# A change to a kernel

A Trainium2 kernel in raw Bass. Each change is traced through the code before it is run; then its result is given, and at the end why.

## The inputs

From the reference program:

~~~python
D_MODEL = 1024
BATCH = 1
SEQ = 1024
DEPTH = 1
MIX_WIDTH = D_MODEL
POOL_WIDTH = MIX_WIDTH // 2
SGU_WIDTH = MIX_WIDTH - POOL_WIDTH
POOL_WINDOWS = (2, 4, 8, 16)
POOL_GROUPS = len(POOL_WINDOWS)
POOL_GROUP_DIM = POOL_WIDTH // POOL_GROUPS
SGU_CHUNK = 128
SGU_HEADS = 4
SGU_HEAD_DIM = SGU_WIDTH // SGU_HEADS
IN_PROJ_WIDTH = POOL_WIDTH + 2 * SGU_WIDTH
PEER_HEADS = 8
PEER_N_KEYS = 128
PEER_N_EXPERTS = PEER_N_KEYS * PEER_N_KEYS
PEER_D_KEY = 256
PEER_HALF = PEER_D_KEY // 2
PEER_TOPK = 16
PEER_TOKEN_BLOCK = 128
N_MOD = 6
EPS = 1e-6
kernel_name = "hybrid_pool_sgu_peer_adaln"
_drawn_inputs = setup_inputs
def setup_inputs(seed: int = 0) -> dict:
    key = jax.random.key(seed)
    ks = jax.random.split(key, 20)
    f = jnp.float32
    D = D_MODEL
    L = DEPTH
    nrm = lambda k, shape, s: jax.random.normal(k, shape, f) * s
    return {
        "x": nrm(ks[0], (BATCH, SEQ, D), 1.0),
        "c": nrm(ks[1], (BATCH, D), 1.0),
        "w_ada": nrm(ks[2], (L, D, N_MOD * D), 0.5 * D ** -0.5),
        "b_ada": nrm(ks[3], (L, N_MOD * D), 0.02),
        "g_norm1": 1.0 + nrm(ks[4], (L, D), 0.05),
        "w_in": nrm(ks[5], (L, D, IN_PROJ_WIDTH), D ** -0.5),
        "w_pool": nrm(ks[6], (L, POOL_GROUPS, POOL_GROUP_DIM, POOL_GROUP_DIM), POOL_GROUP_DIM ** -0.5),
        "pool_scale": 1.0 + nrm(ks[7], (L, POOL_WIDTH), 0.1),
        "sgu_ln_g": 1.0 + nrm(ks[8], (L, SGU_WIDTH), 0.05),
        "sgu_ln_b": nrm(ks[9], (L, SGU_WIDTH), 0.02),
        "w_spatial": nrm(ks[10], (L, SGU_HEADS, SGU_CHUNK, SGU_CHUNK), SGU_CHUNK ** -0.5),
        "b_spatial": 1.0 + nrm(ks[11], (L, SGU_HEADS, SGU_CHUNK), 0.05),
        "w_out": nrm(ks[12], (L, MIX_WIDTH, D), MIX_WIDTH ** -0.5),
        "g_norm2": 1.0 + nrm(ks[13], (L, D), 0.05),
        "w_query": nrm(ks[14], (L, D, PEER_HEADS * PEER_D_KEY), D ** -0.5),
        "sub_keys": nrm(ks[15], (L, PEER_HEADS, 2, PEER_N_KEYS, PEER_HALF), PEER_HALF ** -0.5),
        "expert_down": nrm(ks[16], (L, PEER_N_EXPERTS, D), D ** -0.5),
        "expert_up": nrm(ks[17], (L, PEER_N_EXPERTS, D), PEER_HEADS ** -0.5),
        "g_final": 1.0 + nrm(ks[18], (D,), 0.05),
    }
def setup_inputs(seed=0):
    import zlib
    import numpy as np
    out = dict(_drawn_inputs(seed))
    spreads = {}
    factors = {'g_norm1': 2.98,
     'pool_scale': 2.839,
     'sgu_ln_g': 6.421,
     'sgu_ln_b': 27.971,
     'b_spatial': 4.462,
     'g_norm2': 14.271}
    for name, (base, spread) in spreads.items():
        noise = np.random.default_rng([zlib.crc32(name.encode()), seed]).standard_normal(out[name].shape)
        drawn = base * np.exp(spread * noise) if base else spread * noise
        out[name] = __import__('jax').numpy.asarray(drawn.astype(out[name].dtype))
    for name, factor in factors.items():
        out[name] = (out[name] * factor).astype(out[name].dtype)
    return out
~~~

## The kernel

This version passes the check below. Parts that the changes do not touch are left out, as marked.

~~~python
from contextlib import ExitStack
import numpy as np
import concourse.bass as bass
from concourse import mybir
F32 = mybir.dt.float32
U32 = mybir.dt.uint32
BF16 = mybir.dt.bfloat16
ALU = mybir.AluOpType
ACT = mybir.ActivationFunctionType
AX_X = mybir.AxisListType.X
P = 128
D = 1024
SEQ = 1024
TILES = SEQ // P
KC = D // P
# ... lines 16 to 21 stand in the diff
SIDES = 2 * HEADS
KEYS = 128
TOPK = 16
SLOTS = HEADS * TOPK
EPS = 1e-6
LOWEST = -3.0e38
PAIR = 2
PAIRS = HEADS // PAIR
RING = 8
TURN = PAIR * TOPK
ROWS_STEP = 15
ROUTE_STEPS = 18
SCORE_SLOT = 4
COPY_SLOT = 5
ROUTE_SLOT = 6
EXP_SLOT = 18
GATE_SLOT = 22
ADA_STEPS = KC + 1
EARLY = 6
DIRECT = (1, 3)
SUMMED = (0, 2, 4, 5)
# ... lines 43 to 51 stand in the diff
def shape_constants():
    out = np.zeros((P, C_ALL), np.float32)
# ... lines 54 to 64 stand in the diff
    return out
def build(nc, x, c, w_ada, b_ada, g_norm1, w_in, w_pool, pool_scale, sgu_ln_g, sgu_ln_b, w_spatial_t,
          b_spatial, w_out, g_norm2, w_query_t, sub_keys_t, experts, g_final, constants, x1_dram, out):
    with ExitStack() as ctx:
        def sb(name, shape, dt=F32):
            return ctx.enter_context(nc.sbuf_tensor(name, shape, dt))
        def sem(name):
            return ctx.enter_context(nc.semaphore(name))
        region_a = sb("region_a", [P, 20 * 1024])
        w_in_sb = region_a[:, 0:KC * IN_WIDTH].rearrange("p (k n) -> p k n", k=KC)
        w_out_sb = region_a[:, KC * IN_WIDTH:KC * (IN_WIDTH + D)].rearrange("p (k n) -> p k n", k=KC)
        ring = region_a[:, 0:RING * 2 * D].rearrange("p (r n) -> p r n", r=RING)
        FIRST_SLOTS = 4
        assert FIRST_SLOTS * 2 * D <= KC * IN_WIDTH
        SPARE = RING * 2 * D
        h2_cur = region_a[:, SPARE:SPARE + D]
        squares = region_a[:, SPARE + D:SPARE + 2 * D]
        x1_fin = region_a[:, SPARE + 2 * D:SPARE + 3 * D]
        y = region_a[:, SPARE + 3 * D:SPARE + 4 * D]
        region_b = sb("region_b", [P, 16 * 1024])
        key_map = region_b[:, :].rearrange("p (q k n) -> p q k n", q=PAIRS, k=KC)
        QUARTER = KC * HALF
        ada_stage = [part.rearrange("p (k n) -> p k n", k=KC) for part in (
            region_b[:, QUARTER:2 * QUARTER], region_b[:, 0:QUARTER],
            region_a[:, KC * IN_WIDTH:KC * IN_WIDTH + QUARTER],
            region_a[:, KC * IN_WIDTH + QUARTER:KC * IN_WIDTH + 2 * QUARTER])]
        at = [2 * QUARTER]
        def temp(n):
            at[0] += n
            assert at[0] <= PAIRS * QUARTER
            return region_b[:, at[0] - n:at[0]]
# ... lines 96 to 104 stand in the diff
        vn = temp(HALF)
        u_t = temp(HALF)
        pooled_t = temp(HALF)
        gated = temp(HALF)
        mod = sb("mod", [P, N_MOD, D])
        mod_rows = mod[:, :, :].rearrange("p m d -> p (m d)")
        SHIFT1, SCALE1, GATE1, SHIFT2, SCALE2, GATE2 = range(N_MOD)
        gf = sb("gf", [P, D])
# ... lines 113 to 121 stand in the diff
        small_w = sb("small_w", [P, 4 * HALF])
        w_pool_sb = small_w[:, 0:HALF]
        w_sp_t = small_w[:, HALF:2 * HALF]
        b_sp = small_w[:, 2 * HALF:3 * HALF]
        ln_g = small_w[:, 3 * HALF:4 * HALF]
        ln_b = sb("ln_b", [P, HALF])
        p_scale = sb("p_scale", [P, GROUPS])
        c_cols = sb("c_cols", [P, KC])
        c_act = sb("c_act", [P, KC])
        x1_next = sb("x1_next", [P, D])
        h2_next = sb("h2_next", [P, D])
        h2_t = sb("h2_t", [P, KC, P])
        ones = h2_t[:, 0, :]
        ada_sum = [h2_t[:, 1:5, :].rearrange("p k t -> p (k t)"),
                   mixed_t[:, 0:4, :].rearrange("p k t -> p (k t)")]
# ... lines 137 to 142 stand in the diff
                self.score = wide[:, 0:HALF].rearrange("p (b k) -> p b k", **by_side)
                self.cand = wide[:, HALF:2 * HALF].rearrange("p (h k) -> p h k", **by_head)
                self.cand2 = wide[:, 2 * HALF:3 * HALF].rearrange("p (h k) -> p h k", **by_head)
                self.score2 = wide[:, 2 * HALF:3 * HALF].rearrange("p (b k) -> p b k", **by_side)
                self.top_s, self.top_f = (tops[:, i * 4 * TOPK:(i + 1) * 4 * TOPK].rearrange("p (b k) -> p b k", b=4)
                                          for i in range(2))
                self.sel_f, self.found = (chosen[:, i * 2 * TURN:(i + 1) * 2 * TURN].rearrange(
# ... lines 150 to 156 stand in the diff
                        early[:, 3 * P:3 * P + TURN], early[:, 3 * P + TURN:3 * P + 2 * TURN])
        gate = small_w[:, 3 * HALF + 2 * SLOTS:3 * HALF + 3 * SLOTS]
        act_in, act_out, weight = (small_w[:, 3 * HALF + 3 * SLOTS + i * TURN:3 * HALF + 3 * SLOTS + (i + 1) * TURN]
                                   for i in range(3))
        top_i = sb("top_i", [P, 4, TOPK], U32)
        sel = sb("sel", [P, PAIR, TOPK], U32)
        sel_ab = sb("sel_ab", [P, 2, PAIR, TOPK], U32)
        expert_rows = sb("expert_rows", [P, SLOTS], U32)
        row_stage = [sb(f"row_stage{i}", [P, TOPK], U32) for i in range(PAIR)]
        stat = sb("stat", [P, 16])
        v_stats = sb("v_stats", [P, 6])
        v_mean_var = sb("v_mean_var", [P, 2])
        sums = sb("sums", [P, 2, PAIR])
        zero_bf = ln_b[:, 0:HALF // 2].bitcast(BF16)
# ... lines 171 to 177 stand in the diff
        ps_fold = [ps_v, ps_a, ps_y, ps_sgu]
        ps_h2 = banks[1]
        ps_score = banks[2][:, 0:HALF]
        ps_sum = banks[0]
        s_c = sem("c_loaded")
        s_const = sem("const_loaded")
        s_b_ada = sem("b_ada_loaded")
        s_g1 = sem("g_norm1_loaded")
# ... lines 186 to 201 left out
        s_init = sem("start_values_set")
        s_ssq1 = sem("ssq1_ready")
        s_norm1 = sem("norm1_steps")
        s_h = sem("h_ready")
        s_tr = sem("h_transposed")
        s_ht = sem("h_t_ready")
        s_v = sem("v_psum_ready")
        s_a = sem("a_psum_ready")
        s_u = sem("u_psum_ready")
        s_ln = sem("ln_steps")
# ... lines 212 to 219 stand in the diff
        s_gated = sem("gated_ready")
        s_mixed = sem("mixed_ready")
        s_o = sem("out_psum_ready")
        s_x1 = sem("x1_steps")
        s_x1_st = sem("x1_stored")
        s_x1_free = sem("x1_free")
        s_wq = [sem(f"w_query{q}_loaded") for q in range(PAIRS)]
        s_keys = [sem("keys01_loaded"), sem("keys23_loaded")]
# ... lines 228 to 237 left out
        s_route = sem("route_steps")
# ... lines 239 to 257 left out
        ada_v = w_ada.rearrange("l (p k) n -> (l p) k n", k=KC)
# ... lines 259 to 261 left out
        def apart(engine):
            engine.nop(nofuse=True)
        def mod_before(t):
            return 2 * N_MOD if isinstance(t, int) and t > TILES - 2 else EARLY + t
        @block.sync
        def _(sp):
            sp.sem_inc(s_x1_free, OPEN)
            sp.sem_inc(s_y_free, OPEN)
            sp.dma_start(c_cols[:, :], c.rearrange("b (p k) -> (b p) k", k=KC)).then_inc(s_c, 16)
# ... lines 271 to 283 left out
            sp.dma_start(const[:, :], constants).then_inc(s_const, 16)
            sp.dma_start(x_in, x_v[0]).then_inc(s_x_in, 16)
            sp.dma_start(g1[:, :], g_norm1.partition_broadcast(P)).then_inc(s_g1, 16)
            for n, col in enumerate((2 * HALF, 0, HALF)):
                sp.dma_start(w_in_sb[:, :, col:col + HALF], w_in_v[:, :, col:col + HALF]).then_inc(s_w_in[n], 16)
# ... lines 289 to 296 left out
            sp.dma_start(w_pool_sb.rearrange("p (g d) -> p g d", g=GROUPS),
# ... lines 298 to 302 left out
            def load_x_res(t):
                if not isinstance(t, int) or t >= 1:
# ... lines 305 to 309 left out
            def store_x1(t):
# ... lines 311 to 313 left out
                sp.sem_inc(s_x1_free, 1)
# ... lines 315 to 322 left out
            with sp.Fori(2, TILES - 1) as t:
                mixer_loads(t)
                load_ada_late(t)
                store_x1(t - 2)
            mixer_loads(TILES - 1)
            sp.wait_ge(s_scales, 1)
            sp.dma_start(x1_next[:, :], x1_dram[0]).then_inc(s_x1n, 16)
            sp.wait_ge(s_acc, ADA_STEPS * (2 * N_MOD - len(DIRECT)))
            load_w_query(1)
            store_x1(TILES - 3)
# ... lines 333 to 339 stand in the diff
            sp.wait_ge(s_o, OPEN + TILES)
            sp.dma_start(keys_t[1], sub_keys_t[:, SIDES // 2:SIDES, :]).then_inc(s_keys[1], 16)
            sp.wait_ge(s_x1, OPEN + 2 * TILES)
            load_w_query(3)
            sp.sem_inc(s_free, RING - FIRST_SLOTS)
            store_x1(TILES - 1)
            sp.wait_ge(s_fold, 2 * SIDES)
            sp.dma_start(gf[:, :], g_final.partition_broadcast(P)).then_inc(s_gf, 16)
            def expert_loads(t, last):
                if not last:
                    sp.wait_ge(s_x1f, t + 1)
                    sp.dma_start(x1_next[:, :], x1_dram[t + 1]).then_inc(s_x1n, 16)
                sp.wait_ge(s_fin, OPEN + 4 * (t + 1))
                sp.dma_start(out_v[t], y).then_inc(s_out, 16)
                sp.wait_ge(s_out, 16 * (t + 1))
                sp.sem_inc(s_y_free, 1)
            with sp.Fori(0, TILES - 1) as t:
                expert_loads(t, False)
# ... lines 358 to 372 stand in the diff
                    pool.wait_ge(s_route, OPEN + ROUTE_STEPS * turn + ROWS_STEP)
                    pool.wait_ge(s_free, turn * TURN + i * TOPK + 1)
                    apart(pool)
                    nc.gpsimd.tensor_copy(row_stage[i][:, :],
                                          expert_rows[:, bass.ds((q * PAIR + i) * TOPK, TOPK)]).then_inc(s_staged, 1)
                    pool.wait_ge(s_staged, turn * PAIR + i + 1)
                    for k in range(TOPK):
                        s = i * TOPK + k
                        pool.wait_ge(s_free, turn * TURN + s + 1)
                        apart(pool)
# ... lines 383 to 386 left out
            with pool.Fori(0, TILES) as t:
                with pool.Fori(0, PAIRS) as q:
                    gather_turn(t, q)
        @block.tensor
        def _(pe):
            pe.sem_inc(s_y, OPEN)
            pe.sem_inc(s_o, OPEN)
# ... lines 394 to 400 left out
            def direct(j, copied):
# ... lines 402 to 404 left out
                for k in range(KC):
# ... lines 406 to 419 left out
            def transposes(t):
                pe.wait_ge(s_h, t + 1)
                for k in range(KC):
                    last = nc.tensor.transpose(ps_wide[:, k * P:(k + 1) * P], h[:, k * P:(k + 1) * P], ident)
                    if k % 4 == 3:
                        last.then_inc(s_tr, 1)
            def projection(t):
                pe.wait_ge(s_ht, 2 * (t + 1))
                if isinstance(t, int) and t == 0:
                    pe.wait_ge(s_w_in[0], 16)
                for k in range(KC):
                    last = nc.tensor.matmul(ps_v, h_t[:, k, :], w_in_sb[:, k, 2 * HALF:3 * HALF],
                                            start=(k == 0), stop=(k == KC - 1))
# ... lines 433 to 441 stand in the diff
                for g in range(GROUPS):
                    for k in range(KC):
                        last = nc.tensor.matmul(ps_u[:, g * P:(g + 1) * P],
# ... lines 445 to 459 stand in the diff
                pe.wait_ge(s_ln, 6 * (t + 1))
                for g in range(GROUPS):
                    cols = slice(g * P, (g + 1) * P)
                    last = nc.tensor.matmul(ps_sgu[:, cols], vn[:, cols], w_sp_t[:, cols], start=True, stop=True)
                last.then_inc(s_sgu, 1)
            def mix_pooled(t):
                pe.wait_ge(s_pooled, t + 1)
                pe.wait_ge(s_mod, mod_before(t))
                for g in range(GROUPS):
                    cols = slice(g * P, (g + 1) * P)
                    last = nc.tensor.matmul(ps_y[:, cols], w_pool_sb[:, cols], pooled_t[:, cols], start=True, stop=True)
                last.then_inc(s_y, 1)
            def mix_out(t):
                for part in (0, 1):
                    pe.wait_ge(s_mixed, 2 * t + 1 + part)
                    for n in range(2):
                        for i in range(GROUPS):
                            k = (1 - part) * GROUPS + i
                            last = nc.tensor.matmul(ps_wide[:, n * HALF:(n + 1) * HALF], mixed_t[:, k, :],
                                                    w_out_sb[:, k, n * HALF:(n + 1) * HALF],
# ... lines 480 to 501 stand in the diff
            def mixer_iteration(t):
                pe.wait_ge(s_x1, OPEN + 2 * (t - 1))
                transposes(t)
                mix(t - 1)
                projection(t)
            with pe.Fori(2, TILES - 1) as t:
                mixer_iteration(t)
                spread_late(t)
            def fold_pair(q):
                pe.wait_ge(s_keys[q // 2], 16)
                pe.wait_ge(s_wq[q], 16)
                for half in range(8 * q, 8 * (q + 1)):
                    s, k0 = half // 2, half % 2 * (KC // 2)
# ... lines 515 to 518 left out
                    for k in range(k0, k0 + KC // 2):
# ... lines 520 to 523 left out
            def transposes2(t):
                pe.wait_ge(s_h2, t + 1)
                for k in range(KC):
# ... lines 527 to 529 left out
            def scores(t, q):
                pe.wait_ge(s_h2t, 2 * (t + 1))
                pe.wait_ge(s_score_sb, OPEN + t * PAIRS + q)
                for k in range(KC):
                    last = nc.tensor.matmul(ps_score, h2_t[:, k, :], key_map[:, bass.ds(q, 1), k, :].rearrange("p o n -> p (o n)"),
                                            start=(k == 0), stop=(k == KC - 1))
# ... lines 536 to 541 left out
            def add_expert(turn, s):
                pe.wait_ge(s_diag, turn * TURN + s + 1)
                for n in range(2):
                    last = nc.tensor.matmul(ps_sum[:, n * HALF:(n + 1) * HALF], diag[:, s % RING, :],
                                            ring[:, s % RING, D + n * HALF:D + (n + 1) * HALF],
                                            start=False, stop=False, skip_group_check=True)
                last.then_inc(s_free, 1)
            def expert_turn(t, q, t_next=None, q_next=None):
                for s in range(TURN):
# ... lines 551 to 553 left out
            def expert_tile(t, last):
                pe.wait_ge(s_fin, OPEN + 4 * t)
                clear_sums(False)
                with pe.Fori(0, PAIRS - 1) as q:
                    expert_turn(t, q, t, q + 1)
                if last:
                    expert_turn(t, PAIRS - 1)
                else:
                    transposes2(t + 1)
                    expert_turn(t, PAIRS - 1, t + 1, 0)
# ... lines 564 to 574 stand in the diff
            scores(0, 0)
            mix_out(TILES - 2)
# ... lines 577 to 583 stand in the diff
            mix_out(TILES - 1)
            for q in range(1, PAIRS):
                fold_pair(q)
            pe.wait_ge(s_map, 2 * SIDES)
            pe.wait_ge(s_zeroed, 1)
            pe.wait_ge(s_x1, OPEN + 2 * TILES)
            with pe.Fori(0, TILES - 1) as t:
                expert_tile(t, False)
            expert_tile(TILES - 1, True)
        @block.scalar
        def _(act):
            act.sem_inc(s_score_sb, OPEN)
            act.wait_ge(s_c, 16)
            nc.scalar.activation(c_act[:, :], c_cols[:, :], ACT.Silu).then_inc(s_cact, 1)
            def root(mean_sq, out_col, steps, base, scale):
                act.wait_ge(steps, base + 1)
                nc.scalar.activation(out_col, mean_sq, ACT.Sqrt, bias=eps, scale=scale).then_inc(steps, 1)
            def square1(t):
                act.wait_ge(s_x_in, 16 * (t + 1))
                act.wait_ge(s_tr, 2 * t)
                nc.scalar.activation(h, x_in, ACT.Square, accum_out=stat[:, 0:1]).then_inc(s_ssq1, 1)
                root(stat[:, 0:1], stat[:, 1:2], s_ssq1, 2 * t, 1.0 / D)
            def copy_h_t(t):
                for n in range(2):
                    act.wait_ge(s_tr, 2 * t + n + 1)
# ... lines 609 to 624 stand in the diff
            def copy_early(j, spread):
                act.wait_ge(s_ada_ps, spread)
                nc.scalar.copy(mod_rows[:, j * HALF:(j + 1) * HALF], ps_ada[j % 2]).then_inc(s_mod, 1)
            copy_early(0, 1)
            copy_early(1, 2)
            act.wait_ge(s_const, 16)
            square1(0)
            copy_early(3, 3)
            copy_early(2, 4)
            copy_h_t(0)
            square1(1)
# ... lines 636 to 642 stand in the diff
                act.wait_ge(s_x1n, 16 * (t + 1))
                if not isinstance(t, int) or t > 0:
                    act.wait_ge(s_h2c, t)
                nc.scalar.activation(h2_next[:, :], x1_next[:, :], ACT.Square,
                                     accum_out=stat[:, 4:5]).then_inc(s_ssq2, 1)
                root(stat[:, 4:5], stat[:, 5:6], s_ssq2, 2 * t, 1.0 / D)
            def copy_fold(q):
                for half in range(8 * q, 8 * (q + 1)):
                    s, k0 = half // 2, half % 2 * (KC // 2)
                    room = ps_fold_0[half % 2] if q == 0 else ps_fold[half % 4]
                    act.wait_ge(s_fold, half + 1)
                    nc.scalar.copy(key_map[:, q, k0:k0 + KC // 2, s % 4 * KEYS:(s % 4 + 1) * KEYS],
                                   room.rearrange("p (k n) -> p k n", k=KC // 2)).then_inc(s_map, 1)
            def copy_h2_t(t):
                for n in range(2):
                    act.wait_ge(s_tr2, 2 * t + n + 1)
                    nc.scalar.copy(h2_t[:, 4 * n:4 * n + 4, :].rearrange("p k t -> p (k t)"),
                                   ps_h2[:, n * HALF:(n + 1) * HALF]).then_inc(s_h2t, 1)
            def copy_score(t, q, use=usual):
# ... lines 662 to 664 left out
                nc.scalar.copy(use.score[:, :, :].rearrange("p b k -> p (b k)"), ps_score).then_inc(s_score_sb, 1)
            def expert_weight(turn, q, s):
                act.wait_ge(s_dots, turn * TURN + s + 1)
                nc.scalar.activation(act_out[:, s:s + 1], act_in[:, s:s + 1], ACT.Gelu).then_inc(s_gelu, 1)
                act.wait_ge(s_gelu, turn * TURN + s + 1)
                nc.scalar.mul(weight[:, s:s + 1], gate[:, bass.ds(q * TURN + s, 1)],
                              act_out[:, s:s + 1]).then_inc(s_weight, 1)
                act.wait_ge(s_weight, turn * TURN + s + 1)
                act.wait_ge(s_free, turn * TURN + s + 1)
                nc.scalar.mul(diag[:, s % RING, :], ident, weight[:, s:s + 1]).then_inc(s_diag, 1)
            def exp_logits(turn, use=usual):
                act.wait_ge(s_route, OPEN + ROUTE_STEPS * turn + 10)
                nc.scalar.activation(use.expd, use.logits, ACT.Exp).then_inc(s_exp, 1)
            def expert_turn(t, q, t_next=None, q_next=None):
                turn = t * PAIRS + q
                act.wait_ge(s_route, OPEN + ROUTE_STEPS * (turn + 1))
                for s in range(TURN):
# ... lines 682 to 686 left out
            def expert_tile(t, last):
                with act.Fori(0, PAIRS - 1) as q:
                    expert_turn(t, q, t, q + 1)
                if last:
                    expert_turn(t, PAIRS - 1)
                else:
                    square2(t + 1)
                    copy_h2_t(t + 1)
                    expert_turn(t, PAIRS - 1, t + 1, 0)
                act.wait_ge(s_fin, OPEN + 4 * t + 2)
# ... lines 697 to 703 stand in the diff
            act.wait_ge(s_ada_ps, 2 * N_MOD)
            copy_h2_t(0)
            act.wait_ge(s_norm1, 2 * TILES)
            act.wait_ge(s_tr, 2 * TILES)
# ... lines 708 to 714 stand in the diff
            with act.Fori(0, TILES - 1) as t:
                expert_tile(t, False)
            expert_tile(TILES - 1, True)
        @block.vector
        def _(dve):
            dve.sem_inc(s_x1, OPEN)
            dve.sem_inc(s_route, OPEN)
            dve.sem_inc(s_fin, OPEN)
            dve.wait_ge(s_cact, 1)
            nc.vector.memset(ones, 1.0).then_inc(s_ones, 1)
            nc.vector.tensor_copy(c_wide, c_act[:, :].unsqueeze(2).to_broadcast([P, KC, P])).then_inc(s_ones, 1)
            def sum_ada(stage, total, row, base):
                for k in range(KC):
                    if k == 0:
                        step = nc.vector.tensor_scalar(total, stage[:, k, :], c_act[:, k:k + 1], None, ALU.mult)
                    else:
                        dve.wait_ge(s_acc, base + k)
                        step = nc.vector.scalar_tensor_tensor(out=total, in0=stage[:, k, :], scalar=c_act[:, k:k + 1],
                                                              in1=total, op0=ALU.mult, op1=ALU.add)
                    step.then_inc(s_acc, 1)
                dve.wait_ge(s_acc, base + KC)
                dve.wait_ge(s_b_ada, 16)
                nc.vector.tensor_tensor(total[0:1, :], total[0:1, :], row, ALU.add).then_inc(s_acc, 1)
# ... lines 738 to 746 left out
            def sum_late(t):
                dve.wait_ge(s_ada_w[0], 16 * (2 + t))
                sum_ada(ada_stage[0], ada_sum[0], mod_rows[0:1, bass.ds((EARLY - 1 + t) * HALF, HALF)],
                        ADA_STEPS * (len(SUMMED) - 1 + t))
            def copy_late(t):
                dve.wait_ge(s_ada_ps, EARLY + t)
                apart(dve)
                nc.vector.tensor_copy(mod_rows[:, bass.ds((EARLY - 1 + t) * HALF, HALF)], ps_y).then_inc(s_mod, 1)
            def fold_gain(row, gain):
                nc.vector.scalar_tensor_tensor(out=mod[:, row, :], in0=mod[:, row, :], scalar=1.0,
                                               in1=gain, op0=ALU.add, op1=ALU.mult).then_inc(s_scales, 1)
# ... lines 758 to 762 left out
            def mask_w_spatial():
                dve.wait_ge(s_small, 64)
                w_sp_v = w_sp_t.rearrange("p (g t) -> p g t", g=GROUPS)
                nc.vector.tensor_tensor(w_sp_v, w_sp_v, tril_t.unsqueeze(1).to_broadcast([P, GROUPS, P]),
                                        ALU.mult).then_inc(s_masked, 1)
            def norm1(t):
# ... lines 769 to 771 left out
                nc.vector.scalar_tensor_tensor(out=h, in0=x_in, scalar=stat[:, 2:3], in1=mod[:, SCALE1, :],
                                               op0=ALU.mult, op1=ALU.mult).then_inc(s_norm1, 1)
                dve.wait_ge(s_norm1, 2 * t + 2)
                nc.vector.tensor_tensor(h, h, mod[:, SHIFT1, :], ALU.add).then_inc(s_h, 1)
            def layer_norm_v(t):
# ... lines 777 to 779 left out
                apart(dve)
                nc.vector.bn_aggr(v_mean_var[:, :], v_stats[:, :]).then_inc(s_ln, 1)
                dve.wait_ge(s_v_root, t + 1)
                nc.vector.reciprocal(stat[:, 13:14], stat[:, 12:13]).then_inc(s_ln, 1)
                dve.wait_ge(s_ln, 6 * t + 3)
                dve.wait_ge(s_sgu, t)
                nc.vector.tensor_scalar(vn, ps_v, v_mean_var[:, 0:1], stat[:, 13:14],
                                        ALU.subtract, ALU.mult).then_inc(s_ln, 1)
                dve.wait_ge(s_ln, 6 * t + 4)
# ... lines 789 to 794 stand in the diff
                dve.wait_ge(s_gated, t + 1)
                dve.wait_ge(s_u_sb, t + 1)
                dve.wait_ge(s_o, OPEN + t)
                nc.vector.tensor_tensor(mixed_t[:, GROUPS:KC, :].rearrange("p g t -> p (g t)"), gated, u_t,
                                        ALU.mult).then_inc(s_mixed, 1)
                dve.wait_ge(s_y, OPEN + t + 1)
                nc.vector.tensor_tensor(mixed_t[:, 0:GROUPS, :], ps_y.rearrange("p (g t) -> p g t", g=GROUPS),
                                        p_scale[:, :].unsqueeze(2).to_broadcast([P, GROUPS, P]),
                                        ALU.mult).then_inc(s_mixed, 1)
            def residual1(t):
                dve.wait_ge(s_o, OPEN + t + 1)
                dve.wait_ge(s_x1_free, OPEN + t)
                nc.vector.tensor_tensor(x1, ps_wide[:, :], mod[:, GATE1, :], ALU.mult).then_inc(s_x1, 1)
                dve.wait_ge(s_x1, OPEN + 2 * t + 1)
                dve.wait_ge(s_x_res, 16 * (t + 1))
                nc.vector.tensor_tensor(x1, x1, x_res, ALU.add).then_inc(s_x1, 1)
            dve.wait_ge(s_scales, 1)
            norm1(0)
            norm1(1)
            dve.wait_ge(s_ln_rows, 32)
# ... lines 815 to 820 stand in the diff
            copy_early(5)
            dve.wait_ge(s_mod, EARLY)
            with dve.Fori(1, TILES - 1) as t:
# ... lines 824 to 831 stand in the diff
                nc.vector.reciprocal(stat[:, 6:7], stat[:, 5:6]).then_inc(s_norm2, 1)
                dve.wait_ge(s_norm2, 2 * t + 1)
                nc.vector.scalar_tensor_tensor(out=h2_next[:, :], in0=x1_next[:, :], scalar=stat[:, 6:7],
                                               in1=mod[:, SCALE2, :], op0=ALU.mult, op1=ALU.mult).then_inc(s_norm2, 1)
                dve.wait_ge(s_norm2, 2 * t + 2)
                nc.vector.tensor_tensor(h2_next[:, :], h2_next[:, :], mod[:, SHIFT2, :], ALU.add).then_inc(s_h2, 1)
            def route_step(n, t, q, use=usual):
                exp_v = use.expd.rearrange("p (h k) -> p h k", h=PAIR)
                base = ROUTE_STEPS * (t * PAIRS + q)
                if n == 0:
                    dve.wait_ge(s_score_sb, OPEN + t * PAIRS + q + 1)
                    apart(dve)
# ... lines 844 to 847 left out
                dve.wait_ge(s_route, OPEN + base + n)
                if n in (1, 2, 3, 5, 6, 7, 8):
                    apart(dve)
# ... lines 851 to 860 left out
                elif n == 4:
                    nc.vector.tensor_copy(use.top_f[:, :, :], top_i[:, :, :])
                    s_v4 = use.top_s[:, :, :].rearrange("p (h e) k -> p h e k", e=2)
                    for i in range(PAIR):
                        last = nc.vector.tensor_tensor(
                            use.cand[:, i, :].rearrange("p (a b) -> p a b", a=TOPK),
                            s_v4[:, i, 0, :].unsqueeze(2).to_broadcast([P, TOPK, TOPK]),
                            s_v4[:, i, 1, :].unsqueeze(1).to_broadcast([P, TOPK, TOPK]), ALU.add)
# ... lines 869 to 881 left out
                elif n == 9:
                    nc.vector.tensor_single_scalar(sel_ab[:, 0, :, :], sel[:, :, :], 4, ALU.logical_shift_right)
                    nc.vector.tensor_single_scalar(sel_ab[:, 1, :, :], sel[:, :, :], TOPK - 1, ALU.bitwise_and)
                    last = nc.vector.tensor_tensor(
                        use.logits.rearrange("p (h k) -> p h k", h=PAIR),
                        use.best[:, :, :], use.best[:, :, 0:1].to_broadcast([P, PAIR, TOPK]), ALU.subtract)
                elif n == 10:
                    last = nc.vector.tensor_copy(use.sel_f[:, :, :, :], sel_ab[:, :, :, :])
                elif n == 11:
                    for i in range(PAIR):
                        for e, onehot in enumerate((use.cand, use.cand2)):
# ... lines 893 to 896 left out
                elif n == 12:
                    for i in range(PAIR):
                        for e, onehot in enumerate((use.cand, use.cand2)):
                            v = onehot[:, i, :].rearrange("p (k a) -> p k a", a=TOPK)
                            last = nc.vector.tensor_tensor(
                                v, v, use.top_f[:, 2 * i + e, :].unsqueeze(1).to_broadcast([P, TOPK, TOPK]), ALU.mult)
                elif n == 13:
                    for e, onehot in enumerate((use.cand, use.cand2)):
                        last = nc.vector.tensor_reduce(
                            use.found[:, e, :, :].rearrange("p h k -> p (h k)"),
                            onehot[:, :, :].rearrange("p h (k a) -> p (h k) a", a=TOPK), AX_X, ALU.add)
                elif n == ROWS_STEP - 1:
                    last = nc.vector.scalar_tensor_tensor(
                        out=expert_rows[:, bass.ds(q * TURN, TURN)],
                        in0=use.found[:, 0, :, :].rearrange("p h k -> p (h k)"), scalar=float(KEYS),
                        in1=use.found[:, 1, :, :].rearrange("p h k -> p (h k)"), op0=ALU.mult, op1=ALU.add)
                elif n == ROWS_STEP:
                    dve.wait_ge(s_exp, t * PAIRS + q + 1)
                    last = nc.vector.tensor_reduce(sums[:, 0, :], exp_v, AX_X, ALU.add)
                elif n == ROWS_STEP + 1:
                    last = nc.vector.reciprocal(sums[:, 1, :], sums[:, 0, :])
                else:
                    last = nc.vector.tensor_tensor(
                        gate[:, bass.ds(q * TURN, TURN)].rearrange("p (h k) -> p h k", h=PAIR), exp_v,
                        sums[:, 1, :].unsqueeze(2).to_broadcast([P, PAIR, TOPK]), ALU.mult)
                last.then_inc(s_route, 1)
            def dot(turn, s):
                dve.wait_ge(s_row[s % RING], 16 * (turn * (TURN // RING) + s // RING + 1))
                down = ring[:, s % RING, 0:D]
                nc.vector.tensor_tensor_reduce(down, down, h2_cur, 1.0, 0.0,
                                                      ALU.mult, ALU.add, act_in[:, s:s + 1]).then_inc(s_dots, 1)
            def take_h2(t):
                dve.wait_ge(s_tr2, 2 * (t + 1))
                if not isinstance(t, int) or t > 0:
                    dve.wait_ge(s_dots, t * SLOTS)
                nc.vector.tensor_copy(h2_cur, h2_next[:, :]).then_inc(s_h2c, 1)
            def take_x1(t):
                if not isinstance(t, int) or t > 0:
                    dve.wait_ge(s_fin, OPEN + 4 * t)
                nc.vector.tensor_copy(x1_fin, x1_next[:, :]).then_inc(s_x1f, 1)
            def finish(t):
                dve.wait_ge(s_sum, t + 1)
                dve.wait_ge(s_y_free, OPEN + t)
                nc.vector.tensor_tensor(y, ps_sum[:, :], mod[:, GATE2, :], ALU.mult).then_inc(s_fin, 1)
                dve.wait_ge(s_fin, OPEN + 4 * t + 1)
                dve.wait_ge(s_x1f, t + 1)
                nc.vector.tensor_tensor(y, y, x1_fin, ALU.add).then_inc(s_fin, 1)
# ... lines 944 to 947 left out
                nc.vector.scalar_tensor_tensor(out=y, in0=y, scalar=stat[:, 10:11], in1=gf[:, :],
                                               op0=ALU.mult, op1=ALU.mult).then_inc(s_fin, 2)
            def expert_turn(t, q, t_next=None, q_next=None):
                turn = t * PAIRS + q
                dve.wait_ge(s_h2c, t + 1)
                for s in range(TURN):
# ... lines 954 to 960 left out
            def expert_tile(t, last):
                with dve.Fori(0, PAIRS - 1) as q:
# ... lines 963 to 976 left out
            dve.wait_ge(s_scales, 2)
            norm2(0)
            for n in range(ROWS_STEP):
                route_step(n, 0, 0, first)
            residual1(TILES - 2)
            layer_norm_v(TILES - 1)
            dve.wait_ge(s_ln, 6 * TILES)
# ... lines 984 to 989 stand in the diff
            take_x1(0)
            with dve.Fori(0, TILES - 1) as t:
                expert_tile(t, False)
            expert_tile(TILES - 1, True)
def kernel(x, c, w_ada, b_ada, g_norm1, w_in, w_pool, pool_scale, sgu_ln_g, sgu_ln_b, w_spatial, b_spatial,
           w_out, g_norm2, w_query, sub_keys, expert_down, expert_up, g_final):
    import concourse.bacc as bacc
    from concourse.bass_utils import run_bass_kernel_spmd
    rows = np.ascontiguousarray
    arrays = {
        "x": rows(x), "c": rows(c), "w_ada": rows(w_ada), "b_ada": rows(b_ada).reshape(-1),
        "g_norm1": rows(g_norm1).reshape(-1), "w_in": rows(w_in), "w_pool": rows(w_pool),
        "pool_scale": rows(np.asarray(pool_scale).reshape(GROUPS, P).T),
        "sgu_ln_g": rows(sgu_ln_g).reshape(-1), "sgu_ln_b": rows(sgu_ln_b).reshape(-1),
        "w_spatial_t": rows(np.transpose(np.asarray(w_spatial)[0], (2, 0, 1))).reshape(P, GROUPS * P),
        "b_spatial": rows(b_spatial).reshape(-1),
        "w_out": rows(w_out), "g_norm2": rows(g_norm2).reshape(-1),
        "w_query_t": rows(np.transpose(np.asarray(w_query)[0].reshape(KC, P, PAIRS, 4, P),
                                       (4, 2, 0, 3, 1))).reshape(P, PAIRS, KC, 4 * P),
        "sub_keys_t": rows(np.transpose(np.asarray(sub_keys)[0].reshape(SIDES, KEYS, P), (2, 0, 1))),
        "experts": np.concatenate([np.asarray(expert_down)[0], np.asarray(expert_up)[0]], axis=1),
# ... lines 1011 to 1015 left out
    x1_dram = nc.dram_tensor("x1_scratch", (TILES, P, D), F32).ap()
    out = nc.dram_tensor("out", (1, SEQ, D), F32, kind="ExternalOutput").ap()
# ... lines 1018 to 1020 left out
~~~

## The check

Each version is built for the chip and then run in the instruction-level simulator with its race detector on. The run must end, and the outputs must be finite and agree with the reference within bounds. A version can fail by a data race, a semaphore race, a deadlock, NaN or inf, wrong values, a read of memory that it has not written, or a refusal by the build. The simulator fills memory that was never written with NaN and refuses most reads of bytes that still belong to an earlier tile. The race detector takes semaphore waits and drains, with what follows from them, as order. Queue order serves between TensorE's matmuls and transposes, except in the row-tile case below; on another engine it does not order a compute instruction's write after an earlier compute instruction's read, whatever the distance. It also counts as data races, when nothing orders them, two engines on one PSUM bank and 32-partition quadrant, reads included; two matmuls from different row tiles of one tiling mode into one bank and quadrant; and two Pool instructions in which different Q7 cores both read or both write the same 16 partitions, the cores being counted from each operand's start partition. A wait on an engine's compute instruction covers its earlier compute instructions. Most reads of SBUF or PSUM bytes last written under another tensor's name are refused, padding included.

## Change 1, to the kernel above

~~~diff
--- before.py
+++ after.py
@@ -16,6 +16,7 @@
 HALF = 512
 POOL_WINDOWS = (2, 4, 8, 16)
 GROUPS = len(POOL_WINDOWS)
+HALO = max(POOL_WINDOWS)
 IN_WIDTH = 3 * HALF
 N_MOD = 6
 HEADS = 8
@@ -43,9 +44,7 @@
 OPEN = 1
 C_IDENT = 0
 C_FIRST = P
-C_BAND = C_FIRST + GROUPS * P
-C_PREV = C_BAND + GROUPS * P
-C_TRIL = C_PREV + GROUPS * P
+C_TRIL = C_FIRST + GROUPS * P
 C_IOTA = C_TRIL + P
 C_EPS = C_IOTA + TOPK
 C_ALL = C_EPS + 1
@@ -54,11 +53,7 @@
     out[:, C_IDENT:C_IDENT + P] = np.eye(P)
     s, t = np.arange(P)[:, None], np.arange(P)[None, :]
     for g, w in enumerate(POOL_WINDOWS):
-        near = (s <= t) & (s > t - w)
-        eye = (s == t).astype(np.float32)
-        out[:, C_FIRST + g * P:C_FIRST + (g + 1) * P] = near / np.minimum(t + 1.0, w) - eye
-        out[:, C_BAND + g * P:C_BAND + (g + 1) * P] = near / float(w) - eye
-        out[:, C_PREV + g * P:C_PREV + (g + 1) * P] = (s - P > t - w) / float(w)
+        out[:, C_FIRST + g * P:C_FIRST + (g + 1) * P] = 1.0 / np.minimum(t + 1.0, w)
     out[:, C_TRIL:C_TRIL + P] = s <= t
     out[:, C_IOTA:C_EPS] = np.arange(TOPK)
     out[:, C_EPS] = EPS
@@ -96,9 +91,9 @@
         x_in_and_h = temp(2 * D)
         x_in, h = x_in_and_h[:, 0:D], x_in_and_h[:, D:2 * D]
         h_t = temp(D).rearrange("p (k t) -> p k t", k=KC)
-        a_prev = temp(HALF)
-        a_cur = temp(HALF)
-        assert at[0] == 3 * QUARTER
+        a_t = temp(GROUPS * (HALO + P)).rearrange("p (g t) -> p g t", g=GROUPS)
+        assert at[0] <= 3 * QUARTER
+        at[0] = 3 * QUARTER
         x_res = temp(D)
         mixed_t = temp(D).rearrange("p (k t) -> p k t", k=KC)
         c_wide = x_res.rearrange("p (k n) -> p k n", k=KC)
@@ -113,9 +108,7 @@
         keys_t = [part.rearrange("p (s k) -> p s k", s=SIDES // 2) for part in (gf[:, :], y)]
         const = sb("const", [P, C_ALL])
         ident = const[:, C_IDENT:C_IDENT + P]
-        band_cur = const[:, C_FIRST:C_FIRST + GROUPS * P]
-        band_gen = const[:, C_BAND:C_BAND + GROUPS * P]
-        band_prev = const[:, C_PREV:C_PREV + GROUPS * P]
+        first_factors = const[:, C_FIRST:C_FIRST + GROUPS * P].rearrange("p (g t) -> p g t", g=GROUPS)
         tril_t = const[:, C_TRIL:C_TRIL + P]
         iota16 = const[:, C_IOTA:C_IOTA + TOPK]
         eps = const[:, C_EPS:C_EPS + 1]
@@ -137,6 +130,9 @@
         g1, g2 = x1_next, h2_next
         diag = sb("diag", [P, RING, P])
         x1 = diag[:, :, :].rearrange("p r t -> p (r t)")
+        window_sums = sb("window_sums", [P, (2 * GROUPS - 1) * (HALO + P)])
+        sums_2_8, sums_4_16 = (part.rearrange("p (g t) -> p g t", t=HALO + P) for part in (
+            window_sums[:, 0:GROUPS * (HALO + P)], window_sums[:, GROUPS * (HALO + P):]))
         class Routing:
             def __init__(self, wide, tops, chosen, best, logits, expd):
                 by_side, by_head = (dict(b=4), dict(h=PAIR))
@@ -150,7 +146,7 @@
                     "p (e h k) -> p e h k", e=2, h=PAIR) for i in range(2))
                 self.best = best[:, 0:TURN].rearrange("p (h k) -> p h k", h=PAIR)
                 self.logits, self.expd = logits, expd
-        usual = Routing(small_w, band_cur, band_gen, band_prev,
+        usual = Routing(small_w, window_sums[:, 0:P], window_sums[:, P:2 * P], window_sums[:, 2 * P:2 * P + TURN],
                         *(small_w[:, 3 * HALF + i * SLOTS:3 * HALF + i * SLOTS + TURN] for i in range(2)))
         early = x_in_and_h[:, 3 * HALF:4 * HALF]
         first = Routing(x_in_and_h, early[:, 0:P], early[:, P:2 * P], early[:, 2 * P:2 * P + TURN],
@@ -171,7 +167,7 @@
         banks = [ctx.enter_context(nc.psum_tensor(f"banks{i}", [P, D], F32)) for i in range(4)]
         ps_wide = banks[0]
         ps_v, ps_a = banks[1][:, 0:HALF], banks[1][:, HALF:D]
-        ps_u, ps_pool = banks[2][:, 0:HALF], banks[2][:, HALF:D]
+        ps_u = banks[2][:, 0:HALF]
         ps_y, ps_sgu = banks[3][:, 0:HALF], banks[3][:, HALF:D]
         ps_ada = [banks[3][:, 0:HALF], banks[3][:, HALF:D]]
         ps_fold_0 = [ps_wide[:, 0:HALF], ps_wide[:, HALF:D]]
@@ -212,8 +208,8 @@
         s_v_root = sem("v_root_ready")
         s_a_sb = sem("a_ready")
         s_u_sb = sem("u_t_ready")
-        s_pool = sem("pool_psum_ready")
-        s_turned = sem("pool_state_turned")
+        s_windows = sem("window_sum_steps")
+        s_halo = sem("halo_moved")
         s_pooled = sem("pooled_ready")
         s_y = sem("y_psum_ready")
         s_sgu = sem("sgu_psum_ready")
@@ -333,7 +329,7 @@
             load_x_res(TILES - 1)
             store_x1(TILES - 2)
             sp.wait_ge(s_u, TILES)
-            sp.wait_ge(s_pool, TILES)
+            sp.wait_ge(s_pooled, TILES)
             sp.sem_inc(s_free, FIRST_SLOTS)
             sp.wait_ge(s_route, OPEN + ROUTE_STEPS)
             load_w_query(2)
@@ -358,15 +354,7 @@
             expert_loads(TILES - 1, True)
         @block.gpsimd
         def _(pool):
-            pool.sem_inc(s_turned, OPEN)
-            nc.gpsimd.memset(a_prev, 0.0).then_inc(s_init, 1)
-            def turn_pool_state(t):
-                pool.wait_ge(s_pool, t + 1)
-                apart(pool)
-                nc.gpsimd.tensor_copy(a_prev, a_cur)
-                nc.gpsimd.tensor_copy(band_cur, band_gen).then_inc(s_turned, 1)
-            with pool.Fori(0, TILES - 1) as t:
-                turn_pool_state(t)
+            nc.gpsimd.memset(a_t[:, :, 0:HALO], 0.0).then_inc(s_init, 1)
             def gather_turn(t, q):
                 turn = t * PAIRS + q
                 for i in range(PAIR):
@@ -433,9 +421,13 @@
                 last.then_inc(s_v, 1)
                 if isinstance(t, int) and t == 0:
                     pe.wait_ge(s_w_in[1], 16)
-                for k in range(KC):
-                    last = nc.tensor.matmul(ps_a, h_t[:, k, :], w_in_sb[:, k, 0:HALF],
-                                            start=(k == 0), stop=(k == KC - 1))
+                if not isinstance(t, int) or t > 0:
+                    pe.wait_ge(s_a_sb, t)
+                for g in range(GROUPS):
+                    for k in range(KC):
+                        last = nc.tensor.matmul(ps_a[:, g * P:(g + 1) * P],
+                                                w_in_sb[:, k, g * P:(g + 1) * P], h_t[:, k, :],
+                                                start=(k == 0), stop=(k == KC - 1))
                 last.then_inc(s_a, 1)
                 if isinstance(t, int) and t == 0:
                     pe.wait_ge(s_w_in[2], 16)
@@ -445,15 +437,6 @@
                                                 w_in_sb[:, k, HALF + g * P:HALF + (g + 1) * P], h_t[:, k, :],
                                                 start=(k == 0), stop=(k == KC - 1))
                 last.then_inc(s_u, 1)
-            def mix_pool(t):
-                pe.wait_ge(s_a_sb, t + 1)
-                pe.wait_ge(s_turned, OPEN + t)
-                for g in range(GROUPS):
-                    cols = slice(g * P, (g + 1) * P)
-                    nc.tensor.matmul(ps_pool[:, cols], a_cur[:, cols], band_cur[:, cols], start=True, stop=False)
-                    last = nc.tensor.matmul(ps_pool[:, cols], a_prev[:, cols], band_prev[:, cols],
-                                            start=False, stop=True)
-                last.then_inc(s_pool, 1)
             def mix_spatial(t):
                 if isinstance(t, int) and t == 0:
                     pe.wait_ge(s_mod, EARLY)
@@ -480,22 +463,21 @@
                                                     start=(part == 0 and i == 0), stop=(part == 1 and i == GROUPS - 1))
                 last.then_inc(s_o, 1)
             def mix(t):
-                mix_pool(t)
                 mix_spatial(t)
                 mix_pooled(t)
+                pe.wait_ge(s_ht, 2 * (t + 2))
                 mix_out(t)
             transposes(0)
             projection(0)
             spread_early(4, 4)
             transposes(1)
-            pe.wait_ge(s_init, 1)
-            mix_pool(0)
             spread_early(5, 4)
             pe.wait_ge(s_masked, 1)
             mix_spatial(0)
             pe.wait_ge(s_small, 64)
             mix_pooled(0)
             pe.wait_ge(s_w_out, 16)
+            pe.wait_ge(s_ht, 4)
             mix_out(0)
             projection(1)
             spread_late(1)
@@ -564,11 +546,11 @@
                 clear_sums(True).then_inc(s_sum, 1)
             pe.wait_ge(s_x1, OPEN + 2 * (TILES - 2))
             transposes(TILES - 1)
-            mix_pool(TILES - 2)
             mix_spatial(TILES - 2)
             mix_pooled(TILES - 2)
             pe.wait_ge(s_ht, 2 * TILES)
             fold_pair(0)
+            pe.wait_ge(s_a_sb, TILES - 1)
             transposes2(0)
             pe.wait_ge(s_u_sb, TILES - 1)
             pe.wait_ge(s_map, 8)
@@ -577,7 +559,6 @@
             pe.wait_ge(s_h2t, 2)
             pe.wait_ge(s_score_sb, OPEN + 1)
             projection(TILES - 1)
-            mix_pool(TILES - 1)
             mix_spatial(TILES - 1)
             mix_pooled(TILES - 1)
             pe.wait_ge(s_x1, OPEN + 2 * (TILES - 1))
@@ -609,16 +590,13 @@
                     act.wait_ge(s_u, t)
                     nc.scalar.copy(h_t[:, 4 * n:4 * n + 4, :].rearrange("p k t -> p (k t)"),
                                    ps_wide[:, n * HALF:(n + 1) * HALF]).then_inc(s_ht, 1)
-            def copy_pooled(t):
-                act.wait_ge(s_pool, t + 1)
-                act.wait_ge(s_y, OPEN + t)
-                nc.scalar.copy(pooled_t, ps_pool).then_inc(s_pooled, 1)
             def copy_a_u(t):
                 act.wait_ge(s_ln, 6 * t + 2)
                 nc.scalar.activation(stat[:, 12:13], v_mean_var[:, 1:2], ACT.Sqrt, bias=eps).then_inc(s_v_root, 1)
                 act.wait_ge(s_a, t + 1)
-                act.wait_ge(s_turned, OPEN + t)
-                nc.scalar.copy(a_cur, ps_a).then_inc(s_a_sb, 1)
+                act.wait_ge(s_halo, t)
+                nc.scalar.copy(a_t[:, :, HALO:HALO + P],
+                               ps_a.rearrange("p (g t) -> p g t", g=GROUPS)).then_inc(s_a_sb, 1)
                 act.wait_ge(s_u, t + 1)
                 act.wait_ge(s_mixed, 2 * t)
                 nc.scalar.copy(u_t, ps_u).then_inc(s_u_sb, 1)
@@ -636,7 +614,6 @@
             copy_a_u(0)
             with act.Fori(1, TILES - 1) as t:
                 copy_h_t(t)
-                copy_pooled(t - 1)
                 square1(t + 1)
                 copy_a_u(t)
             def square2(t):
@@ -697,7 +674,6 @@
                 nc.scalar.activation(squares, y, ACT.Square, accum_out=stat[:, 8:9]).then_inc(s_ssq3, 1)
                 root(stat[:, 8:9], stat[:, 9:10], s_ssq3, 2 * t, 1.0 / D)
             copy_h_t(TILES - 1)
-            copy_pooled(TILES - 2)
             act.wait_ge(s_scales, 2)
             square2(0)
             copy_fold(0)
@@ -708,7 +684,6 @@
             copy_score(0, 0, first)
             copy_a_u(TILES - 1)
             exp_logits(0, first)
-            copy_pooled(TILES - 1)
             for q in range(1, PAIRS):
                 copy_fold(q)
             act.wait_ge(s_x1_free, OPEN + TILES)
@@ -789,6 +764,44 @@
                 nc.vector.tensor_tensor(vn, vn, ln_g, ALU.mult).then_inc(s_ln, 1)
                 dve.wait_ge(s_ln, 6 * t + 5)
                 nc.vector.tensor_tensor(vn, vn, ln_b[:, :], ALU.add).then_inc(s_ln, 1)
+            def pool_windows(t):
+                first_tile = isinstance(t, int) and t == 0
+                base = 4 * t if first_tile else 4 * t + 1
+                end = HALO + P
+                dve.wait_ge(s_a_sb, t + 1)
+                if first_tile:
+                    dve.wait_ge(s_init, 1)
+                else:
+                    dve.wait_ge(s_halo, t)
+                nc.vector.tensor_tensor(sums_2_8[:, :, 1:end], a_t[:, :, 1:end], a_t[:, :, 0:end - 1],
+                                        ALU.add).then_inc(s_windows, 1)
+                dve.wait_ge(s_windows, base + 1)
+                nc.vector.tensor_tensor(sums_4_16[:, :, 3:end], sums_2_8[:, 1:GROUPS, 3:end],
+                                        sums_2_8[:, 1:GROUPS, 1:end - 2], ALU.add).then_inc(s_windows, 1)
+                dve.wait_ge(s_windows, base + 2)
+                nc.vector.tensor_tensor(sums_2_8[:, 2:GROUPS, 7:end], sums_4_16[:, 1:GROUPS - 1, 7:end],
+                                        sums_4_16[:, 1:GROUPS - 1, 3:end - 4], ALU.add).then_inc(s_windows, 1)
+                dve.wait_ge(s_windows, base + 3)
+                nc.vector.tensor_tensor(sums_4_16[:, 2:3, 15:end], sums_2_8[:, 3:4, 15:end],
+                                        sums_2_8[:, 3:4, 7:end - 8], ALU.add).then_inc(s_windows, 1)
+                dve.wait_ge(s_windows, base + 4)
+                dve.wait_ge(s_y, OPEN + t)
+                pooled = pooled_t.rearrange("p (g t) -> p g t", g=GROUPS)
+                whole = [sums_2_8[:, 0, HALO:end], sums_4_16[:, 0, HALO:end],
+                         sums_2_8[:, 2, HALO:end], sums_4_16[:, 2, HALO:end]]
+                for g, w in enumerate(POOL_WINDOWS):
+                    if first_tile:
+                        last = nc.vector.tensor_tensor(pooled[:, g, :], whole[g], first_factors[:, g, :], ALU.mult)
+                    else:
+                        last = nc.vector.scalar_tensor_tensor(out=pooled[:, g, :], in0=whole[g], scalar=1.0 / w,
+                                                              in1=a_t[:, g, HALO:end],
+                                                              op0=ALU.mult, op1=ALU.subtract)
+                if first_tile:
+                    last.then_inc(s_windows, 1)
+                    dve.wait_ge(s_windows, 5)
+                    last = nc.vector.tensor_tensor(pooled, pooled, a_t[:, :, HALO:end], ALU.subtract)
+                last.then_inc(s_pooled, 1)
+                nc.vector.tensor_copy(a_t[:, :, 0:HALO], a_t[:, :, P:end]).then_inc(s_halo, 1)
             def mix(t):
                 dve.wait_ge(s_sgu, t + 1)
                 nc.vector.tensor_tensor(gated, ps_sgu, b_sp, ALU.add).then_inc(s_gated, 1)
@@ -815,6 +828,7 @@
             layer_norm_v(0)
             sum_early(4)
             dve.wait_ge(s_const, 16)
+            pool_windows(0)
             mask_w_spatial()
             sum_early(5)
             copy_early(4)
@@ -824,8 +838,9 @@
                 mix(t - 1)
                 norm1(t + 1)
                 residual1(t - 1)
+                sum_late(t)
                 layer_norm_v(t)
-                sum_late(t)
+                pool_windows(t)
                 copy_late(t)
             def norm2(t):
                 dve.wait_ge(s_ssq2, 2 * (t + 1))
@@ -984,6 +999,7 @@
             for n in range(ROWS_STEP, ROUTE_STEPS):
                 route_step(n, 0, 0, first)
             nc.vector.memset(ln_b[:, 0:HALF // 2], 0.0).then_inc(s_zeroed, 1)
+            pool_windows(TILES - 1)
             mix(TILES - 1)
             residual1(TILES - 1)
             take_h2(0)
~~~

### Trace

1. Hunks in order.
- Constants: HALO=16. Two band tables go, and C_FIRST now holds 1/min(t+1,w).
- region_b: a_prev and a_cur become a_t [4 x 144].
- window_sums (7*144 floats) is new and also serves `usual` Routing.
- ps_pool goes. s_pool and s_turned become s_windows and s_halo.
- SP waits s_pooled instead of s_pool before freeing slots and before load_w_query(2).
- Pool: only the halo memset stays.
- PE: ps_a is computed transposed behind s_a_sb. mix_pool goes, and s_ht waits precede mix_out. s_a_sb 7 precedes transposes2(0).
- ACT: copy_pooled goes; copy_a_u fills a_t behind s_halo.
- DVE: pool_windows is added at t=0, in the loop and at t=7. sum_late moves ahead of layer_norm_v.

2. Space and shapes. QUARTER=4096, and at[0] starts at 8192. x_in_and_h takes 2048, h_t 1024 and a_t 576, so at[0]=11840, under 12288. It is then set to 12288. a_t occupies floats 11264..11839 of region_b. window_sums adds 1008 floats and const loses 1024, so SBUF does not grow.

3. Window arithmetic. Step 1 writes columns 1..143 of four groups. Step 2 adds offset 2 into groups 1..3 from column 3. Step 3 adds offset 4 into groups 2 and 3 from column 7. Step 4 adds offset 8 for group 3 from column 15. The results at 16..143 are sums of 2, 4, 8 and 16 elements, all from written columns. Tile 0 multiplies by 1/min(t+1,w) and subtracts a; later tiles use 1/w. Both match the old bands. All operands are F32 in SBUF, which VectorE may read and write.

4. s_windows counts. Tile 0 makes 5 increments. Tile 1 has base 5 and waits 6, 7, 8 and 9; tile 7 has base 29. Each dependent step waits on its producer. The Trainium skill (VectorE page) says a same-engine read after write needs such a wait, and these are present. The tile-0 product is also covered, by `dve.wait_ge(s_windows, 5)`.

5. Halo. Tile 0 reads columns 0..15 after s_init 1. The copy of 128..143 into 0..15 follows the base+1 wait, so step 1 has finished reading its target. Before ACT writes a_t for tile t it waits s_halo t. That wait also covers the DVE reads of tile t-1, and DVE waits s_halo t before reading the halo. Closed between tiles.

6. PSUM. Could PE overwrite ps_a while ACT still reads it? For t>0 projection waits s_a_sb t, and transposes2(0), which writes banks[1], waits s_a_sb 7. Four start groups run one after another in one bank; each is complete before the next starts, so cleared bits lose nothing. Removing copy_pooled drops an indirect wait for the reads of ps_wide. `pe.wait_ge(s_ht, 2 * (t + 2))` restores it, with value 4 for mix_out(0) and the kept 2*TILES for tile 6.

7. The sum_late move. Could ada_sum[0] be overwritten while PE spreads it? copy_late(t-1) waits s_ada_ps EARLY+t-1, so spread_late(t-1) is done; ahead of t=1, copy_early(5) ends the early part. Its s_acc base is unaffected by the move.

8. Progress. At t=0, projection(0) precedes spread_early(4), and sum_early(4) precedes pool_windows(0), so no cycle forms. At t=3, PE needs s_pooled 3 and s_mod 8 from DVE trip 2. pool_windows(3) needs s_a_sb 4, which needs projection(3) and s_halo 3. At the end, pool_windows(7) needs s_a_sb 8 and s_y OPEN+7. The routing steps before it need exp_logits, which ACT issues after copy_a_u(7), itself needing only s_halo 7 and s_mixed 14. No cycle appears.

9. Reuse of window_sums by routing. Turn 1 writes follow mix(7), whose s_y OPEN+8 comes from a PE instruction behind s_pooled 8. That covers the window reads. Closed.

10. Reuse of a_t's bytes. key_map's quarter q=2 is floats 8192..12287, containing a_t. copy_fold(2) follows fold_pair(2), which PE issues after mix_out(7) and its wait s_mixed 16. mix(7) follows the halo copy on DVE, so that write is ordered.

11. Does the w_query load for pair 2 meet a_t earlier? The body of load_w_query is left out. Printed facts point to staging in quarter q, folded in place. key_map[:, q] is [KC, 512], exactly the shape of one w_query_t quarter. load_w_query(1) waits for the last ada sum, which frees quarter 1 (ada_stage[0]). load_w_query(3) waits s_x1 OPEN+16, which frees quarter 3's x_res and mixed_t. load_w_query(2) waits s_u 8 (h_t), formerly s_pool 8 (a_cur and a_prev), and s_route OPEN+18 (`first`, in x_in_and_h). Those are exactly quarter 2's tenants.

12. Now the last trip of pool_windows, t=7. `last.then_inc(s_pooled, 1)` brings s_pooled to 8, on the final scalar_tensor_tensor. After it comes, unconditionally, `nc.vector.tensor_copy(a_t[:, :, 0:HALO], a_t[:, :, P:end]).then_inc(s_halo, 1)`, raising s_halo to 8. SP waits s_u 8, s_pooled 8 and s_route OPEN+18. The route steps up to 17 of turn 0 stand before pool_windows(7) on DVE, so s_route covers nothing newer. s_pooled covers only earlier instructions. Nobody in the printed SP lines waits s_halo 8 or a later DVE event before load_w_query(2). The DMA may therefore write floats 11264..11839 while the copy reads columns 128..143 and writes columns 0..15 of each group. The old pool state did not have this tail: mix_pool(7) was the last access and turn_pool_state stopped at tile 6.

13. Does the first ring release matter too? FIRST_SLOTS covers 8192 floats of w_in, whose last reader is the projection under s_u 8. Closed.

14. Weighing. Arithmetic, counts, PSUM and progress hold. The fault is the surplus halo copy at tile 7, unordered against the w_query(2) DMA on every schedule as far as waits go. The destination is inferred from the waits and shapes, since the helper's body is left out. If the DMA wins, the halo copy also spoils query weights, but the detector would report the unordered pair first. Forecast: a data race.

Verdict before the run: it fails with a data race (chance of passing: 10 in 100).

### Result

The version failed with a data race.

~~~text
RaceCondition: Single-core race (core 0)
WRITE(region_b) without proper synchronization with prior op READ(region_b) which is DVE instruction #338, but this WRITE is only synchronized with DVE instructions through #337. The current op is SDMA packets on HWDGE queue of SP (qSPDynamicHW) engines 0,1,2,3,4,5,6,7,8,9,10,11,12,13,14,15 (#54 on engine 0).
Prior Instruction I-4207 : DVE TensorCopy out=[dt.float32@region_b_set+11264:[[16384, 128], [144, 4], [1, 16]]] in=[dt.float32@region_b_set+11392:[[16384, 128], [144, 4], [1, 16]]]  update:S[halo_moved]++1
Current Instruction I-160 :  SP DMACopy wait:S[route_steps]>=19 out=[dt.float32@region_b_set+8192:[[16384, 128], [1, 4096]]] in=[dt.float32@w_query_t_set+8192:[[16384, 128], [1, 4096]]] queue=qSPDynamicHW mode=Copy oob_is_err=True cce_op=AluOpType.bypass single_packet=False ant_dge_precooked=True  update:S[w_query2_loaded]+=16
~~~

## Trying a fix

Step 12 found it: DVE instruction #338 is the tile-7 halo copy, reading region_b from 11392; the `w_query2_loaded` DMA writes 8192..12287, ordered only through #337. No tile 8 uses that halo, so the repair omits the copy instead of adding a wait.

~~~diff
--- before.py
+++ after.py
@@ -802,5 +802,6 @@
                     last = nc.vector.tensor_tensor(pooled, pooled, a_t[:, :, HALO:end], ALU.subtract)
                 last.then_inc(s_pooled, 1)
-                nc.vector.tensor_copy(a_t[:, :, 0:HALO], a_t[:, :, P:end]).then_inc(s_halo, 1)
+                if not isinstance(t, int) or t < TILES - 1:
+                    nc.vector.tensor_copy(a_t[:, :, 0:HALO], a_t[:, :, P:end]).then_inc(s_halo, 1)
             def mix(t):
                 dve.wait_ge(s_sgu, t + 1)
~~~

Tiles 0 to 6 still copy, so s_halo ends at 7, the largest count that any printed wait asks for. At tile 7 the last DVE access to a_t is then the instruction that raises s_pooled to 8, which SP awaits before the DMA. No space or other count changes. The remaining risk is a second fault that this race hid, in the reuse of window_sums or of the PSUM banks; the printed waits appear to cover both. Chance of passing: 86 in 100.

The patched version passed the check.

The run confirms that the surplus tile-7 copy was the fault and that no second fault lay behind it under the check; the patched version was not run on a chip. The guard cures it: the unordered access is gone, and no wait is added. It gives up nothing of the change, since the dropped halo had no reader.

## Why change 1 failed

The rule is the check's: a wait on an engine's compute instruction covers that one and its earlier compute instructions, not the next. Before the change, `mix_pool(7)` waited s_turned OPEN+7, so s_pool 8 also carried the last Pool copy.

On a chip the pair is unordered too, and the Trainium skill (the architecture overview) calls unsynchronized access a real hazard: a late halo write would put pool values into the query weights.

The trace in hindsight. The forecast was right, and by the real cause; step 12 decided it.

Step 8 is false in "itself needing only s_halo 7 and s_mixed 14": `copy_a_u(7)` also waits s_ln 44, s_a 8 and s_u 8. Its finding of no cycle stands.

Step 11 rested on the left-out body of `load_w_query`, inferring the destination from shapes and waits. The message settles it: out at region_b 8192, 4096 floats per partition.

To carry over. When a per-tile helper still touches a buffer after the increment that outside waiters use, check the last tile: see whether that access still runs and whether some wait ahead of the buffer's next user, such as a DMA, covers it.
